# A change to a kernel

A Trainium2 kernel in raw Bass. Each change is traced through the code before it is run; then its result is given, and at the end why.

## The inputs

From the reference program:

~~~python
D_MODEL = 1024
BATCH = 1
SEQ = 512
DEPTH = 1
N_HEADS = 8
HEAD_DIM = 64
ATTN_WIDTH = N_HEADS * HEAD_DIM
KV_RANK = 128
IDX_HEADS = 8
IDX_DIM = 64
TOPK_MAX = 256
Q_BLOCK = 128
CHUNK = 128
GMLP_GROUPS = 4
GMLP_GROUP_DIM = 128
GMLP_WIDTH = GMLP_GROUPS * GMLP_GROUP_DIM
NUM_BUCKETS = 32
MAX_DISTANCE = 128
N_GROUPS = 4
EXPERTS_PER_GROUP = 8
N_EXPERTS = N_GROUPS * EXPERTS_PER_GROUP
TOP_K_INNER = 2
D_FF_EXPERT = 256
EPS = 1e-6
IN_SIZES = (ATTN_WIDTH, KV_RANK, IDX_HEADS * IDX_DIM, IDX_DIM, IDX_HEADS, GMLP_WIDTH, GMLP_WIDTH, D_MODEL, D_MODEL)
IN_COLS = ATTN_WIDTH + KV_RANK + IDX_HEADS * IDX_DIM + IDX_DIM + IDX_HEADS + 2 * GMLP_WIDTH + 2 * D_MODEL
DEPTH_2 = 2
N_HEADS_2 = 16
ATTN_WIDTH_2 = N_HEADS_2 * HEAD_DIM
DILATED_PATTERNS = ((128, 1), (512, 4), (2048, 16))
N_GROUPS_2 = len(DILATED_PATTERNS)
FOX_Q_BLOCK = 128
ROT_DIM = HEAD_DIM // 4
ROPE_THETA = 500000.0
D_FF = -(-8 * D_MODEL // (3 * 256)) * 256
RMS_EPS = 1e-6
NEG_INF = -1e30
def setup_inputs(seed=0):
    out = dict(first_inputs(seed))
    for name, value in second_inputs(seed + 1).items():
        if name != "x":
            out[name + "_2"] = value
    return out
def setup_inputs(seed=0):
    import zlib
    import numpy as np
    out = dict(_drawn_inputs(seed))
    spreads = {}
    factors = {'kv_norm_g': 4.367,
     'ln_v_g': 8.0,
     'ln_v_b': 5.228,
     'b_spatial': 8.0,
     'norm1_g': 3.17,
     'router_expert_b': 2.69,
     'final_norm_g': 4.301,
     'a_norm_2': 8.0,
     'b_norm_2': 6.675,
     'final_norm_2': 7.146,
     'ffn_norm_2': 5.805}
    for name, (base, spread) in spreads.items():
        noise = np.random.default_rng([zlib.crc32(name.encode()), seed]).standard_normal(out[name].shape)
        drawn = base * np.exp(spread * noise) if base else spread * noise
        out[name] = __import__('jax').numpy.asarray(drawn.astype(out[name].dtype))
    for name, factor in factors.items():
        out[name] = (out[name] * factor).astype(out[name].dtype)
    return out
~~~

## The kernel

This version passes the check below. Parts that the changes do not touch are left out, as marked.

~~~python
import concourse.bass as bass
from concourse import mybir
from contextlib import ExitStack
F32 = mybir.dt.float32
F32R = mybir.dt.float32r
I32 = mybir.dt.int32
ALU = mybir.AluOpType
ACT = mybir.ActivationFunctionType
AXX = mybir.AxisListType.X
P = 128
T = 512
NT = T // P
D = 1024
KD = D // P
HALF = 512
HH = 8
DH = 64
NE = 32
NG = 4
# ... lines 20 to 29 left out
R = 64
SLOTS = 50
TRIPS = SLOTS // 2 - 1
# ... lines 33 to 49 left out
B_DIL = 25
# ... lines 51 to 58 left out
QUAD = 4
NORM_IN, NORM_MOE, NORM_A, NORM_F0, NORM_B, NORM_F1 = range(6)
def two_blocks_kernel(nc, a):
    ctx = ExitStack()
    def at(name, kb, shape, dt=F32):
        return nc.alloc_sbuf_tensor_at(name, shape, dt, offset=int((kb + 16) * 1024))
    X = at("X", 1, [P, NT, D])
# ... lines 66 to 75 left out
    gg = small("gg", [P, KD])
    r12 = small("r12", [P, 2, NT])
    rstd2 = small("rstd2", [P, NT])
# ... lines 79 to 85 left out
    rms = small("rms", [P, NT])
    rstd = small("rstd", [P, NT])
    ids = small("ids", [P, 2 * NT], I32)
    gate_w = small("gate_w", [P, 2, NT])
# ... lines 90 to 98 left out
    rsum = small("rsum", [P, 32])
    rinv = small("rinv", [P, 32])
# ... lines 101 to 114 left out
    h_high = at("h_high", 77, [P, KD, T], F32R)
    h_low = at("h_low", 93, [P, KD, T], F32R)
    AR = 109
    xn = at("xn", AR + 80, [P, NT, D])
    band = at("band", AR + 16, [P, HH, BAND])
    qT = at("qT", AR, [P, 4, T])
    qi_first = at("qi_first", AR + 8, [P, 4, T], F32R)
    qi_last = at("qi_last", AR + 36, [P, 4, T], F32R)
    PT = at("PT", AR + 94, [P, 2, T])
# ... lines 124 to 126 left out
    KT = at("KT", AR + 8, [P, 4, T])
    V = at("V", AR + 24, [P, NT, HALF])
# ... lines 129 to 132 left out
    toep = at("toep", AR + 64, [P, HH, T])
# ... lines 134 to 141 left out
    idx_r = at("idx_r", AR + 80, [P, NT, T], F32R)
# ... lines 143 to 149 stand in the diff
    u_high = at("u_high", 9, [P, 4, T], F32R)
    w_uk = at("w_uk_s", 13, [P, HALF])
    w_uv = at("w_uv_s", 15, [P, HALF])
    g_wide = at("g_wide", AR + 72, [P, D])
# ... lines 154 to 190 left out
    xg = at("xg", 29, [R, 2, D])
# ... lines 192 to 196 left out
    het = at("het", AR + 87, [P, 2, R])
    y_out = at("y_out", AR + 88, [R, 2, D])
    y_in = at("y_in", AR, [P, 2, NT, D])
    gw1 = at("gw1", AR + 32, [P, D])
# ... lines 201 to 214 left out
    fqT = [at("fqT0", AR, [P, 2, T]), at("fqT1", AR + 12, [P, 2, T])]
    fkT = [at("fkT0", AR + 4, [P, 2, T]), at("fkT1", AR + 16, [P, 2, T])]
    fV = [at("fV0", AR + 8, [P, NT, QUAD * DH]), at("fV1", AR + 20, [P, NT, QUAD * DH])]
# ... lines 218 to 223 stand in the diff
    fw_split = at("fw_split", AR + 40.5, [P, KD, 32], F32R)
# ... lines 225 to 230 left out
    d_band = nc.dram_tensor("d_band", [HH, P * BAND], F32, kind="Internal").ap()
    d_rows = nc.dram_tensor("d_rows", [2 * T, D], F32, kind="Internal").ap()
# ... lines 233 to 239 stand in the diff
    TB = bank[4:6]
    SB = bank[6:8]
# ... lines 242 to 245 left out
    def sem(name):
        return ctx.enter_context(nc.semaphore(name))
# ... lines 248 to 263 left out
    phase_done = sem("phase_done")
# ... lines 265 to 268 left out
    nm_root = sem("nm_root")
    nm_rows = sem("nm_rows")
    turned = sem("turned")
    turn_high = sem("turn_high")
    turn_free = sem("turn_free")
# ... lines 274 to 301 left out
    at_scores = sem("at_scores")
# ... lines 303 to 312 stand in the diff
    at_done = sem("at_done")
# ... lines 314 to 356 left out
    m_down = sem("m_down")
# ... lines 358 to 363 stand in the diff
    dl_rot = sem("dl_rot")
# ... lines 365 to 404 left out
    tile_loaded = [tile0_loaded, tile1_loaded, tile2_loaded, tile3_loaded]
# ... lines 406 to 415 left out
    GROUP_ORDER = [1, 2, 0]
# ... lines 417 to 433 left out
    PICKS_AFTER = [2, 1, 2, 1, 2, 1, 2, 2, 1, 2] + [1, 1, 2] * 4 + [0, 0] + [1] * 4
    PICKS = [list(range(sum(PICKS_AFTER[:u]), sum(PICKS_AFTER[:u + 1]))) for u in range(33)]
    GATE_STEPS = [2] * 32
    FOX_STEPS = [4] * 8 + [3] * 8
    OUT_STEPS = [3] * 8 + [2] * 8
    GATE_ENDS = [KD * (i + 1) for i in range(8)]
    FOX_ENDS = [KD * (i + 1) for i in range(8)]
    OUT_ENDS = [4 * (i + 1) for i in range(8)] + [32 + 2 * (i + 1) for i in range(8)]
    AO_FILL = [("chunk", c) for c in range(4)] + [("first", h, t) for h in range(2) for t in range(NT)]
    AO_FILL.insert(10, ("tile", 0))
    AO_FILL += [("last", 0, 0), ("tile", 1), ("last", 1, 0), ("last", 0, 1), ("tile", 2), ("last", 1, 1),
                ("last", 0, 2), ("tile", 3), ("last", 1, 2), ("last", 0, 3), ("last", 1, 3)]
    AO_LENGTH = [4 if f[0] in ("first", "last") else 1 for f in AO_FILL]
    AO_ENDS = [sum(AO_LENGTH[:i + 1]) for i in range(len(AO_FILL))]
    AO_STEPS = [0, 0, 2, 2, 4, 4, 4, 4, 4, 4, 4, 5, 5, 5, 4, 4]
    def groups_after(steps, ends):
        done = [sum(steps[:u + 1]) for u in range(len(steps))] + [max(ends)]
        return [[i for i, e in enumerate(ends) if (done[u - 1] if u else 0) < e <= done[u]] for u in range(len(done))]
# ... lines 452 to 455 left out
        return OUT_LAST[g - 16] + (6, 2)
# ... lines 457 to 462 stand in the diff
        return t[:, chunk, tile:T:NT]
    @block.sync
    def _(sp):
# ... lines 466 to 472 left out
        def load_wide(n, w, k0, col):
            dst = shaped(raw, n % 2, 4)
            load(n, n % 2, [(dst[:, 2 * i:2 * i + 2, :],
                             by_k(w)[:, k0 + 2 * i:k0 + 2 * i + 2, col:col + 512]) for i in range(2)])
# ... lines 477 to 525 left out
        for half in range(2):
# ... lines 527 to 583 left out
        sp.dma_start(gw1[:, :], a["final_norm_g"].partition_broadcast(P)).then_inc(gains_loaded, 16)
# ... lines 585 to 589 left out
        next_down(2 * n_less2 + 1, 1)
# ... lines 591 to 602 stand in the diff
# ... lines 603 to 620 left out
        for v in range(6):
            for kind in range(3):
# ... lines 623 to 634 stand in the diff
                    if v % 3 == 2 and kind == 1 and kh == 0:
                        stored_rows(v // 3, 0)
                    if v == 3 and kind == 1 and kh == 0:
                        stored_sums(0)
                        stored_rows(0, 1)
        for half in range(2):
# ... lines 641 to 680 left out
# ... lines 681 to 687 stand in the diff
# ... lines 688 to 693 left out
        for kh in range(2):
# ... lines 695 to 698 left out
        for t in range(NT):
            sp.wait_ge(nm_rows, 7 * NT + t + 1)
# ... lines 701 to 703 left out
    def _(pe):
        def phase_mark():
            pe.drain().then_inc(phase_done, 1)
# ... lines 707 to 727 left out
        def keep_clock(n, place=SB[1], cols=512):
            for _ in range(n):
                pe.matmul(place[:, 0:cols], ident, cst[:, 0:cols], start=True, stop=True)
        chunk = [0]
        def turn(tiles):
            m = chunk[0]
            chunk[0] += 1
            if m >= 2:
                pe.wait_ge(turn_free, m - 1)
            for t, src in enumerate(tiles):
                last = pe.transpose(TB[m % 2][:, t * P:(t + 1) * P], src, ident)
            last.then_inc(turned, 1)
# ... lines 740 to 782 left out
        def tall(n, j0, before=None):
# ... lines 784 to 827 left out
        for kh in range(2):
# ... lines 829 to 840 left out
        unit = 0
# ... lines 842 to 881 left out
        pe.wait_ge(turn_free, chunk[0])
        pe.wait_ge(ix_relu, (NT - 1) * HH)
# ... lines 884 to 890 stand in the diff
                qt, h = divmod(u, heads)
                if u >= deep:
                    pe.wait_ge(at_max, base + u - deep + 2)
                for i in range(2):
                    rows = slice(DH * i, DH * i + DH)
                    pe.matmul(S3[i][:, 0:(qt + 1) * P], q_[rows, h // 2, qt * P:(qt + 1) * P],
                              k_[rows, h // 2, 0:(qt + 1) * P], start=True, stop=False)
                for i in range(2):
# ... lines 899 to 905 stand in the diff
                    last = pe.transpose(T3[u % deep][:, kt * P:(kt + 1) * P],
                                        sc_[:, u % 3, kt * P:(kt + 1) * P], ident)
# ... lines 908 to 930 stand in the diff
                for step in steps[first:first + each[u] + each[u + 1]]:
                    step()
# ... lines 933 to 939 stand in the diff
        pe.wait_ge(masks_made, 1)
        def late_gate(i, k):
# ... lines 942 to 950 left out
            last = pass3(G[2 + i % 2][:, :], (wh[:, k, cc], wl[:, k, cc]),
                         (h_high[:, k, :], h_low[:, k, :]), k == 0, k == KD - 1)
            if k == KD - 1:
                last.then_inc(in_out, 1)
        def picked(qt, h):
# ... lines 956 to 962 stand in the diff
        for b in range(4):
# ... lines 964 to 970 stand in the diff
                elif m == 1:
                    pe.wait_ge(at_done, NT)
                for k in range(4):
                    cc = slice(m * P, (m + 1) * P)
# ... lines 975 to 980 stand in the diff
            for kh in range(2):
                if half == 0:
                    pe.wait_ge(pj_low, 4 * kh + 4)
# ... lines 984 to 988 left out
                by_rows(B_WOUT + 2 * half + kh, 4, (merged_high[kh], merged_low[kh]), 0, 4, G, wait_free, wo_out,
# ... lines 990 to 992 left out
        pe.wait_ge(turn_free, chunk[0])
# ... lines 994 to 1029 left out
        m_gath = [m_gath0, m_gath1]
# ... lines 1031 to 1056 left out
        def down(j, b, uses, come=None):
# ... lines 1058 to 1064 left out
            pe.wait_ge(m_y, j + 1)
            for c in range(2):
# ... lines 1067 to 1074 stand in the diff
            rows_come(b, 1)
# ... lines 1076 to 1088 left out
        pe.wait_ge(m_he, 2 * n_trips)
        pe.matmul(SB[1][0:R, 0:R], ident[:, 0:R], ident[:, 0:R], start=True, stop=True)
# ... lines 1091 to 1098 stand in the diff
        def project(v, i, between=None):
            kind, q = divmod(i, 4)
            pair, kh = slot_parts(v, q)
# ... lines 1102 to 1125 left out
        def project_values(v, first, between=None):
# ... lines 1127 to 1179 left out
        first = chunk[0]
        first_turns(X, lambda n: pe.wait_ge(y_summed, n))
# ... lines 1182 to 1187 stand in the diff
            project(0, i)
        project_values(0, 8)
        unit0 = 32
        for v in range(6):
# ... lines 1192 to 1194 left out
            units = NT * per_tile
# ... lines 1196 to 1216 left out
            def times_values(u):
                t, q = divmod(u, per_tile)
                pe.wait_ge(at_copied, unit0 + u + 1)
                if q == 0:
                    pe.wait_ge(at_done, NT * (v + 1) + t - 1)
                for e in range(hu):
                    h = first_head(q, hu) + 2 * e
                    keys = ([t, t - 1] if t else [0, 0]) if g == 0 else [t]
                    for z, kt in enumerate(keys):
                        o = (e * len(keys) + z) * P
                        last = pe.matmul(G[t % 2][:, h * DH:(h + 1) * DH], dPT[:, u % 3, o:o + P],
                                         dV[:, v % 2, kt, h * DH:(h + 1) * DH], start=(z == 0), stop=(z == len(keys) - 1))
                if q == per_tile - 1:
                    last.then_inc(at_out, 1)
# ... lines 1231 to 1379 left out
        def diagonal(qt, h):
# ... lines 1381 to 1400 left out
        for r in range(4):
            pe.wait_ge(fo_evac, 8 * (r + 1))
            if r < 3:
# ... lines 1404 to 1415 stand in the diff
        for g in range(16, 24):
# ... lines 1417 to 1424 left out
    def _(act):
        def phase_mark():
            act.drain().then_inc(phase_done, 1)
# ... lines 1428 to 1430 left out
        def split_high(n, slot, uses):
            act.wait_ge(raw_loaded[slot], 32 * uses)
            act.activation(w_high[:, slot, :], raw[:, slot, :], ACT.Copy).then_inc(high_done, 1)
# ... lines 1434 to 1440 left out
        def norm_tile(q, t, ready, count):
            act.wait_ge(ready, count)
            act.activation(xn[:, t, :], X[:, t, :], ACT.Square, accum_out=ss[:, t:t + 1]).then_inc(nm_squares, 1)
            act.wait_ge(nm_squares, q + 1)
            act.activation(rms[:, t:t + 1], ss[:, t:t + 1], ACT.Sqrt, bias=eps_col[:, :], scale=1.0 / D)\
               .then_inc(nm_root, 1)
        def second_squares(t):
            act.wait_ge(nm_rows, 2 * NT + t + 1)
            act.activation(y_in[:, 1, t, :], xn[:, t, :], ACT.Square, accum_out=ss[:, t:t + 1]).then_inc(nm_squares, 1)
            act.wait_ge(nm_squares, 3 * NT + t + 1)
            act.activation(rms[:, t:t + 1], ss[:, t:t + 1], ACT.Sqrt, bias=eps_col[:, :], scale=1.0 / D)\
               .then_inc(nm_root, 1)
        def root_table():
            act.activation(eps_root[:, :], eps_col[:, :], ACT.Sqrt)
        chunk = [0]
        def turned_high(dst, scale=None):
            m = chunk[0]
            chunk[0] += 1
            act.wait_ge(turned, m + 1)
            kw = {} if scale is None else {"scale": scale}
            act.activation(dst, TB[m % 2][:, :], ACT.Copy, **kw).then_inc(turn_high, 1)
# ... lines 1462 to 1536 left out
        for m in range(4):
            act.wait_ge(kv_out, m + 1)
            act.activation(KT[:, m, :], G[m][:, :], ACT.Copy).then_inc(kv_copied, 1)
        phase_end(1)
# ... lines 1541 to 1547 stand in the diff
                act.wait_ge(at_turned, base + u + 1)
                act.activation(pt_[:, u % deep, 0:k], T3[u % deep][:, 0:k], ACT.Copy).then_inc(at_copied, 1)
            def unit(u):
                k = (u // heads + 1) * P
                act.wait_ge(at_max, base + u + 1)
                act.activation(sc_[:, u % 3, 0:k], sc_[:, u % 3, 0:k], ACT.Exp, bias=nmx[:, u:u + 1], scale=-1.0,
# ... lines 1554 to 1561 stand in the diff
                    empty(i)
                if u == NT * heads - 1:
# ... lines 1564 to 1571 stand in the diff
        def take_gate(i):
            act.wait_ge(in_out, 28 + i + 1)
            act.activation(gates[:, 8 + i, :], G[2 + i % 2][:, :], ACT.Copy).then_inc(in_evac, 1)
        def gate_blocks(i):
            if i % 2:
                ahead(B_GATES + 4 + i // 2)
            if 2 <= i < 6:
                act.wait_ge(gm_mul, i - 1)
                act.activation(u_high[:, i - 2, :], uT[:, i - 2, :], ACT.Copy).then_inc(gm_high, 1)
# ... lines 1581 to 1589 stand in the diff
            act.wait_ge(pj_sum, c + 1)
            act.activation(merged_high[c // 4][:, c % 4, :], gates[:, c, :], ACT.Copy).then_inc(pj_high, 1)
# ... lines 1592 to 1689 left out
        split_high(B_DIL, B_DIL % 2, B_DIL // 2 + 1)
# ... lines 1691 to 1706 stand in the diff
        phase_mark()
        def empty_pair(v, i):
            kind, q = divmod(i, 4)
            pair, kh = slot_parts(v, q)
            for t in (2 * pair, 2 * pair + 1) if kh else ():
# ... lines 1712 to 1716 left out
        def next_block(v, i):
            kind, q = divmod(i, 4)
            pair, kh = slot_parts(v, q)
# ... lines 1720 to 1724 left out
        def after_group(f):
            what = AO_FILL[f]
            if what[0] == "chunk":
                act.wait_ge(ao_out, f + 1)
                act.activation(h_high[:, what[1], :], G[2 + f % 2][:, :], ACT.Copy).then_inc(ao_high, 1)
            elif what[0] == "tile":
                act.wait_ge(ao_out, f + 1)
                act.activation(h_high[:, 4:8, what[1] * P:what[1] * P + P],
                               G[2 + f % 2][:, :].rearrange("p (k n) -> p k n", k=4), ACT.Copy).then_inc(ao_high, 1)
# ... lines 1734 to 1740 stand in the diff
        unit0 = 32
        for v in range(6):
# ... lines 1743 to 1747 left out
            units = NT * per_tile
            def copy(u):
                act.wait_ge(at_turned, unit0 + u + 1)
                act.activation(dPT[:, u % 3, :], TB[u % 2][:, :], ACT.Copy).then_inc(at_copied, 1)
# ... lines 1752 to 1755 left out
            def unit(u):
                act.wait_ge(at_max, unit0 + u + 1)
                for e in range(hu):
                    col = HH * (u // per_tile) + first_head(u % per_tile, hu) + 2 * e
                    last = act.activation(dsc[:, u % 3, e * w:(e + 1) * w], dsc[:, u % 3, e * w:(e + 1) * w],
                                          ACT.Exp, bias=nmx[:, col:col + 1], accum_out=sums[:, col:col + 1])
                last.then_inc(at_prob, 1)
                if g == 0 and u and u % per_tile == 0:
                    merge_weights(u // per_tile - 1)
                if g == 0 and u == units - 1:
                    merge_weights(NT - 1)
# ... lines 1767 to 1802 left out
            norm_tile(NT * 4 + t, t, ao_free, AO_FILL.index(("last", 1, t)) + 1)
# ... lines 1804 to 1850 left out
        def fox_blocks(r, i):
            if i in (1, 3, 7):
                ahead(B_FOX + 3 * r + min(i // 2, 2))
        def out_ahead(g):
# ... lines 1855 to 1861 left out
        act.activation(lgT[:, :], SB[0][0:32, :], ACT.Copy).then_inc(fo_high, 1)
# ... lines 1863 to 1865 left out
        act.activation(fe[:, :, :], fe[:, :, :], ACT.Ln, bias=ones_col[:, :]).then_inc(fo_l, 1)
# ... lines 1867 to 1883 stand in the diff
# ... lines 1884 to 1893 left out
    def _(dve):
        def phase_mark():
            dve.drain().then_inc(phase_done, 1)
# ... lines 1897 to 1899 left out
        steps = [0]
        def step(ins):
            steps[0] += 1
            ins.then_inc(dve_step, 1)
            dve.wait_ge(dve_step, steps[0])
        def mul(out, x, y):
            return dve.tensor_tensor(out=out, in0=x, in1=y, op=ALU.mult)
        def add(out, x, y):
            return dve.tensor_tensor(out=out, in0=x, in1=y, op=ALU.add)
        def sub(out, x, y):
            return dve.tensor_tensor(out=out, in0=x, in1=y, op=ALU.subtract)
        chunk = [0]
        highs = [0]
        def turned_low(dst, high, scale=None):
            m = chunk[0]
            chunk[0] += 1
            highs[0] += 1
            dve.wait_ge(turn_high, highs[0])
            if scale is None:
                last = sub(dst, TB[m % 2][:, :], high.bitcast(F32))
            else:
                last = dve.scalar_tensor_tensor(out=dst, in0=TB[m % 2][:, :], scalar=scale,
                                                in1=high.bitcast(F32), op0=ALU.mult, op1=ALU.subtract)
            last.then_inc(turn_free, 1)
# ... lines 1924 to 1928 left out
        def norm_tile(q, t, dst, wide=None, turned=False):
            dve.wait_ge(nm_root, q + 1)
            step(dve.reciprocal(rstd[:, t:t + 1], rms[:, t:t + 1]))
            if wide is None:
                last = dve.tensor_scalar(dst[:, t, :], X[:, t, :], rstd[:, t:t + 1], None, ALU.mult)
            elif turned:
                last = dve.scalar_tensor_tensor(out=dst[:, t, :].rearrange("p (k q) -> p q k", k=KD),
                                                in0=X[:, t, :].rearrange("p (q k) -> p q k", k=KD),
                                                scalar=rstd[:, t:t + 1],
                                                in1=wide[:, :].rearrange("p (q k) -> p q k", k=KD),
                                                op0=ALU.mult, op1=ALU.mult)
            else:
                last = dve.scalar_tensor_tensor(out=dst[:, t, :], in0=X[:, t, :], scalar=rstd[:, t:t + 1],
                                                in1=wide[:, :], op0=ALU.mult, op1=ALU.mult)
            last.then_inc(nm_rows, 1)
# ... lines 1944 to 2004 left out
        unit = 0
        for qt in range(1, NT):
# ... lines 2007 to 2051 left out
        for g in range(4):
# ... lines 2053 to 2055 left out
            add(sc[:, 0, :].rearrange("p (c i) -> p c i", c=NT), G[g][:, :].rearrange("p (c i) -> p c i", c=NT),
                bs_b[:, g, :].unsqueeze(1).broadcast_to([P, NT, P])).then_inc(gm_free, 1)
# ... lines 2058 to 2065 stand in the diff
                dve.wait_ge(at_scores, base + u + 1)
                if u >= 3:
# ... lines 2068 to 2093 stand in the diff
                pick_eight(2 + i // (TOPK // 8), i % (TOPK // 8))
            else:
# ... lines 2096 to 2106 stand in the diff
            dve.wait_ge(pj_high, c + 1)
            sub(merged_low[c // 4][:, c % 4, :], gates[:, c, :], merged_high[c // 4][:, c % 4, :].bitcast(F32))\
               .then_inc(pj_low, 1)
        for b in range(4):
            if b % 2 == 0:
                dve.wait_ge(late_sigmoid, 1 + b // 2)
            for m in range(4):
                c = 4 * (b // 2) + m
                dve.wait_ge(pj_out, 4 * b + m + 1)
                g = gates[:, KD + c if b % 2 == 0 else c, :]
# ... lines 2117 to 2124 stand in the diff
                merge(c)
# ... lines 2126 to 2172 left out
        groups = logit[:, :, 0:NG]
# ... lines 2174 to 2179 left out
        step(dve.scalar_tensor_tensor(out=el2[:, :, :], in0=oh[:, 0, :, :], scalar=NEG, in1=el[:, :, :],
                                      op0=ALU.mult, op1=ALU.add))
# ... lines 2182 to 2192 left out
        step(dve.scalar_tensor_tensor(out=more[:, :], in0=SB[1][0:NE, 0:steps_of], scalar=1.0 / R,
                                      in1=cst[0:NE, C_SLOT + 1:C_SLOT + T // R], op0=ALU.mult, op1=ALU.is_gt))
# ... lines 2195 to 2212 left out
        step(dve.scalar_tensor_tensor(out=cut7[:, :, :], in0=by_pair(posf).broadcast_to([P, 2 * NT, steps_of]),
                                      scalar=1.0 / R,
                                      in1=cst[:, C_SLOT + 1:C_SLOT + T // R].unsqueeze(1)
                                      .broadcast_to([P, 2 * NT, steps_of]), op0=ALU.mult, op1=ALU.is_ge))
        step(reduce(cut[:, :], cut7[:, :, :], ALU.add))
        step(dve.scalar_tensor_tensor(out=row_of[:, :], in0=cut[:, :], scalar=float(-R), in1=posf[:, :],
                                      op0=ALU.mult, op1=ALU.add))
        step(dve.tensor_tensor(out=row_hot[:, :, :],
                               in0=cst[:, C_SLOT:C_SLOT + R].unsqueeze(1).broadcast_to([P, 2 * NT, R]),
                               in1=by_pair(row_of).broadcast_to([P, 2 * NT, R]), op=ALU.is_equal))
# ... lines 2223 to 2226 left out
        step(dve.scalar_tensor_tensor(out=starts[:, :], in0=G[0][:, NE:2 * NE], scalar=float(NE - 1), in1=slots,
                                      op0=ALU.add, op1=ALU.subtract))
        places(over, starts[:, :])
        step(dve.scalar_tensor_tensor(out=over[:, :], in0=cut[:, :], scalar=1.0, in1=over[:, :],
                                      op0=ALU.min, op1=ALU.mult))
# ... lines 2232 to 2236 left out
        step(dve.tensor_tensor(out=slotf[:, :, :], in0=ends[0:1, :].unsqueeze(1).broadcast_to([1, SLOTS - NE, NE]),
                               in1=cst[0:1, C_SLOT:C_SLOT + SLOTS - NE].unsqueeze(2).broadcast_to([1, SLOTS - NE, NE]),
                               op=ALU.is_le))
# ... lines 2240 to 2253 left out
        m_gath = [m_gath0, m_gath1]
# ... lines 2255 to 2258 left out
        def inner(j, b):
# ... lines 2260 to 2265 left out
            mul(he[:, :], sg[:, :], gated[:, FE:2 * FE]).then_inc(m_he, 1)
# ... lines 2267 to 2269 left out
        def out(j, b, i):
            dve.wait_ge(m_down, j + 1)
# ... lines 2272 to 2278 stand in the diff
                out(j - 2, b, i)
# ... lines 2280 to 2282 left out
        dve.drain().then_inc(m_y, 1)
# ... lines 2284 to 2291 left out
        n_trips = dve.value_load(trips[0:1, 0:1], min_val=NE // 2, max_val=TRIPS)
# ... lines 2293 to 2311 left out
        dve.wait_ge(high_done, B_DIL + 1)
# ... lines 2313 to 2345 stand in the diff
            order = order_of(v)
# ... lines 2347 to 2361 left out
        def after_group(f):
# ... lines 2363 to 2366 left out
            elif what[0] == "tile":
                dve.wait_ge(ao_high, 4 + what[1] + 1)
                part = (slice(0, P), slice(4, 8), slice(what[1] * P, what[1] * P + P))
# ... lines 2370 to 2529 left out
        def add_fox(g):
# ... lines 2531 to 2536 left out
        out_groups = groups_after(OUT_STEPS, OUT_ENDS)
        for r in range(4):
            def decay(t, h, k):
# ... lines 2540 to 2554 stand in the diff
        for g in range(16, 24):
            add_fox(g)
# ... lines 2557 to 2565 left out
    def _(pool):
        def split_low(n, slot):
            pool.wait_ge(high_done, n + 1)
            for q in range(4):
                cols = slice(512 * q, 512 * q + 512)
# ... lines 2571 to 2603 left out
        m_gath = [m_gath0, m_gath1]
# ... lines 2605 to 2628 left out
        def step(j, b):
            pool.wait_ge(m_turned, j + 1)
            gather(j + 2, b, 2 * j + 1)
            pool.wait_ge(m_y, j - 1)
            scatter(j - 3, 1 - b, 2 * j + 2)
# ... lines 2634 to 2636 left out
        n_trips = pool.value_load(trips[0:1, 0:1], min_val=NE // 2, max_val=TRIPS)
# ... lines 2638 to 2734 left out
~~~

## The check

Each version is built for the chip and then run in the instruction-level simulator with its race detector on. The run must end, and the outputs must be finite and agree with the reference within bounds. A version can fail by a data race, a semaphore race, a deadlock, NaN or inf, wrong values, a read of memory that it has not written, or a refusal by the build. The simulator fills memory that was never written with NaN and refuses most reads of bytes that still belong to an earlier tile.

## Change 1, to the kernel above

~~~diff
--- before.py
+++ after.py
@@ -143,7 +143,7 @@
     sc = at("sc", AR + 88, [P, 3, T])
     misc = at("misc", AR + 92, [P, NT, 256])
     ws_t = at("ws_t", AR + 96, [P, 4, P])
-    o_t = at("o_t", 1, [P, 4, T])
+    o_tok = at("o_tok", 1, [P, NT, HALF])
     ckvT = at("ckvT", 9, [P, T])
     ki_high = at("ki_high", 11, [P, T], F32R)
     ki_low = at("ki_low", 1, [P, T], F32R)
@@ -218,6 +218,7 @@
     ncb = [at("ncb0", AR + 24, [P, QUAD, T]), at("ncb1", AR + 32, [P, QUAD, T])]
     o_high = at("o_high", AR + 40, [P, KD, T], F32R)
     o_low = at("o_low", AR + 56, [P, KD, T], F32R)
+    fo_tok = at("fo_tok", AR + 72, [P, NT, QUAD * DH])
     fsc = at("fsc", AR + 76, [P, 3, T])
     fPT = at("fPT", AR + 82, [P, 2, T])
     fw_raw = at("fw_raw", AR + 40, [P, KD, 16])
@@ -233,7 +234,6 @@
     d_y = nc.dram_tensor("d_y", [2 * T, D], F32, kind="Internal").ap()
     d_o = nc.dram_tensor("d_o", [2, T, D], F32, kind="Internal").ap()
     d_c = nc.dram_tensor("d_c", [16, T], F32, kind="Internal").ap()
-    d_r = nc.dram_tensor("d_r", [T], F32, kind="Internal").ap()
     d_ms = nc.dram_tensor("d_ms", [2, 2, 2, T, HH], F32, kind="Internal").ap()
     bank = [ctx.enter_context(nc.psum_tensor(f"bank{i}", [P, 512], F32)) for i in range(8)]
     G = bank[0:4]
@@ -303,10 +303,6 @@
     at_read = sem("at_read")
     at_max = sem("at_max")
     at_prob = sem("at_prob")
-    at_norm = sem("at_norm")
-    at_high = sem("at_high")
-    o_split_high = sem("o_split_high")
-    o_split_low = sem("o_split_low")
     at_turned = sem("at_turned")
     at_copied = sem("at_copied")
     at_out = sem("at_out")
@@ -358,6 +354,7 @@
     m_y = sem("m_y")
     m_idx = sem("m_idx")
     y_summed = sem("y_summed")
+    xg_free = sem("xg_free")
     row_moved = sem("row_moved")
     dl_out = sem("dl_out")
     dl_evac = sem("dl_evac")
@@ -457,6 +454,8 @@
     def ffn_part(r, half, i):
         part = 1 - i if r == 2 and half else i
         return 4 * part, min(4, FF_ROUNDS[r] - 4 * part)
+    R_MOVED = 16 * NT * NT
+    Y_COLS = [slice(0, 256), slice(256, 512), slice(512, D)]
     def tokens(t, chunk, tile, order):
         if order == 0:
             return t[:, chunk, tile * P:(tile + 1) * P]
@@ -591,12 +590,14 @@
         next_up(2 * n_less2 + 3, 1)
         next_down(2 * n_less2 + 2, 0)
         next_down(2 * n_less2 + 3, 1)
+        sp.wait_ge(xg_free, 1)
+        load_wide(B_DIL + 1, a["a_w_in_2"][0], 4, 3 * D * GROUP_ORDER[0])
         sp.wait_ge(phase_done, 3 * 6)
-        for t in range(NT):
+        for piece, cols in enumerate(Y_COLS):
             for k in range(2):
-                r = k * T + t * P
-                sp.dma_start(y_in[:, k, t, :], d_y[r:r + P, :]).then_inc(tile_loaded[t], 16)
-        load_wide(B_DIL + 1, a["a_w_in_2"][0], 4, 3 * D * GROUP_ORDER[0])
+                landed = tile_loaded[k if piece == 0 else piece + 1]
+                sp.dma_start(y_in[:, k, :, cols], d_y[k * T:(k + 1) * T, cols].rearrange("(t p) n -> p t n", p=P))\
+                  .then_inc(landed, 16)
         def dil_block(v, kind, kh):
             load_wide(B_DIL + (v * 3 + kind) * 2 + kh, a["a_w_in_2"][0], 4 * kh,
                       3 * D * group_of(v) + kind * D + HALF * (v // 3))
@@ -623,12 +624,13 @@
                 for kh in range(2):
                     if v or kind:
                         dil_block(v, kind, kh)
-                    if v == 0 and kind == 1 and kh == 0:
+                    if v == 0 and kind == 1 and kh == 1:
                         sp.wait_ge(nm_rows, 4 * NT)
-                        sp.dma_start(d_r.rearrange("(t p) -> p t", p=P), r12[:, 0, :],
-                                     allow_slow_non_contiguous=True).then_inc(row_moved, 16)
-                        sp.wait_ge(row_moved, 16)
-                        sp.dma_start(r12[:, 1, :], d_r.rearrange("(p t) -> p t", t=NT)).then_inc(row_moved, 16)
+                        for tile in range(NT):
+                            quarter = slice(P // NT * tile, P // NT * (tile + 1))
+                            for i in range(NT):
+                                sp.dma_start(r12[quarter, 1, i:i + 1], r12[i:P:NT, 0, tile:tile + 1],
+                                             allow_slow_non_contiguous=True).then_inc(row_moved, 16)
                     if v == 0 and kind == 2 and kh == 0:
                         sp.wait_ge(dl_out, NT)
                         sp.dma_start(X[:, :, :], xn[:, :, :]).then_inc(x_again, 16)
@@ -681,7 +683,7 @@
         fox_load(1, 0)
         sp.wait_ge(fo_row, 1)
         sp.dma_start(d_c, cT[:, :]).then_inc(row_moved, 16)
-        sp.wait_ge(row_moved, 48)
+        sp.wait_ge(row_moved, R_MOVED + 16)
         decay_rows(0)
         decay_rows(1)
         for r in range(1, 4):
@@ -884,7 +886,7 @@
         for t in range(NT):
             pe.matmul((SB + TB)[t][:, :], ckvT[:, t * P:(t + 1) * P], w_uv[:, :], start=True, stop=True)\
               .then_inc(kv_out, 1)
-        def attend(base, norms, tile0, q_, k_, v_, sc_, pt_, mask, steps, each, heads=HH, turns=0):
+        def attend(base, tile0, q_, k_, v_, sc_, pt_, mask, steps, each, heads=HH, turns=0):
             deep = 2
             units = NT * heads
             def scores(u):
@@ -899,7 +901,7 @@
                     cols, adds = mask(qt, h + i)
                     pe.matmul(S3[i][:, cols], ident_r[:, :], adds, start=False, stop=True).then_inc(at_scores, 1)
             def turn_probs(u):
-                pe.wait_ge(at_norm, norms + u + 1)
+                pe.wait_ge(at_prob, base + u + 1)
                 if u >= deep:
                     pe.wait_ge(at_copied, base + u - deep + 1)
                 for kt in range(u // heads + 1):
@@ -908,23 +910,22 @@
                 last.then_inc(at_turned, 1)
             def times_values(u):
                 qt, h = divmod(u, heads)
-                pe.wait_ge(at_copied, base + u + 2)
-                if h == 0 and tile0 + qt >= 2:
+                pe.wait_ge(at_copied, base + u + 1)
+                if h == 0 and qt >= 2:
                     pe.wait_ge(at_done, tile0 + qt - 1)
                 for kt in range(qt + 1):
-                    for i in range(2):
-                        last = pe.matmul(G[qt % 2][DH * i:DH * i + DH, h // 2 * P:(h // 2 + 1) * P],
-                                         v_[:, kt, (h + i) * DH:(h + i + 1) * DH], pt_[:, i, kt * P:(kt + 1) * P],
-                                         start=(kt == 0), stop=(kt == qt))
-                if h == heads - 2:
+                    last = pe.matmul(G[qt % 2][:, h * DH:(h + 1) * DH], pt_[:, u % deep, kt * P:(kt + 1) * P],
+                                     v_[:, kt, h * DH:(h + 1) * DH], start=(kt == 0), stop=(kt == qt))
+                if h == heads - 1:
                     last.then_inc(at_out, 1)
             def pair(u):
-                if u:
-                    times_values(u - 2)
                 turn_probs(u)
+                if u >= 1:
+                    times_values(u - 1)
                 turn_probs(u + 1)
                 if u + deep < units:
                     scores(u + deep)
+                times_values(u)
             scores(0)
             for u in range(0, units, 2):
                 first = sum(each[:u])
@@ -933,7 +934,7 @@
                 if u == 0 and turns:
                     pe.wait_ge(turn_free, turns)
                 pair(u)
-            times_values(units - 2)
+            times_values(units - 1)
             return steps[sum(each):]
         pe.wait_ge(kv_copied, 8)
         pe.wait_ge(turn_free, chunk[0])
@@ -956,7 +957,7 @@
             if h == 0:
                 pe.wait_ge(ix_masked, qt + 1)
             return slice(0, (qt + 1) * P), idx_r[:, qt, 0:(qt + 1) * P]
-        attend(0, 0, 0, qT, KT, V, sc, PT, picked,
+        attend(0, 0, qT, KT, V, sc, PT, picked,
                [lambda i=i, k=k: late_gate(i, k) for i in range(8) for k in range(KD)], GATE_STEPS)
         pe.wait_ge(g_done, 4)
         pe.wait_ge(in_evac, 32)
@@ -964,7 +965,7 @@
             block_ready(B_PROJ + b)
             wh, wl = weights((B_PROJ + b) % 2, 4)
             if b == 1:
-                pe.wait_ge(o_split_low, 4)
+                pe.wait_ge(turn_free, chunk[0])
             for m in range(4):
                 if b:
                     pe.wait_ge(pj_free, 4 * (b - 1) + m + 1)
@@ -975,6 +976,11 @@
                     mov = (u_high[:, k, :], u_low[:, k, :]) if b % 2 == 0 else (h_high[:, k, :], h_low[:, k, :])
                     last = pass3(G[PJ_BANK[b][m]][:, :], (wh[:, k, cc], wl[:, k, cc]), mov, k == 0, k == 3)
                 last.then_inc(pj_out, 1)
+                if b == 0 and m < 2:
+                    pe.wait_ge(at_done, NT)
+                    pe.wait_ge(at_copied, 32)
+                    for c in (2 * m, 2 * m + 1):
+                        turn([o_tok[:, t, c * P:(c + 1) * P] for t in range(NT)])
         phase_mark()
         phase_mark()
         for half in range(2):
@@ -1067,8 +1073,8 @@
                 for half in range(2):
                     if come and c + half == 2:
                         come()
-                    last = pe.matmul(G[2 + half][0:R, :], het[:, c, :], w[:, c, 512 * half:512 * half + 512],
-                                     start=(c == 0), stop=(c == 1))
+                    last = pe.matmul(G[2 + half][R * half:R * half + R, :], het[:, c, :],
+                                     w[:, c, 512 * half:512 * half + 512], start=(c == 0), stop=(c == 1))
             last.then_inc(m_down, 1)
         n_trips = pe.value_load(trips[0:1, 0:1], min_val=NE // 2, max_val=TRIPS)
         for b in range(2):
@@ -1091,8 +1097,8 @@
         turn_he()
         down(2 * n_trips - 1, 1, n_trips)
         phase_mark()
-        keep_clock(16)
-        pe.wait_ge(y_summed, 2)
+        keep_clock(11)
+        pe.wait_ge(y_summed, 1)
         keep_clock(1)
         phase_mark()
         phase_mark()
@@ -1182,6 +1188,8 @@
         for c in range(2, KD + 2):
             pe.wait_ge(turn_free, first + c - 1)
             first_four(c - 2)
+            if c in (2, 4):
+                pe.wait_ge(y_summed, 2 * NT if c == 2 else 3 * NT)
             if c < KD:
                 turn([X[:, t, c * P:(c + 1) * P] for t in range(NT)])
         for i in range(4, 8):
@@ -1404,12 +1412,14 @@
                 steps = [lambda i=i, k=k: project_fox(r + 1, i, k) for i in range(8) for k in range(KD)]
             else:
                 steps = [lambda g=g, i=i: out_fox(g, i) for g in range(16) for i in range(out_group(g)[3])]
-            rest = attend(96 + 16 * r, 32 + 16 * r, 28 + NT * r, fqT[r % 2], fkT[r % 2], fV[r % 2], fsc, fPT, diagonal,
+            rest = attend(96 + 16 * r, 28 + NT * r, fqT[r % 2], fkT[r % 2], fV[r % 2], fsc, fPT, diagonal,
                           steps, FOX_STEPS if r < 3 else OUT_STEPS, QUAD, chunk[0])
             for step in rest[:len(rest) // 2] if r == 3 else rest:
                 step()
             pe.wait_ge(at_done, 28 + NT * (r + 1))
             pe.wait_ge(at_copied, 96 + 16 * (r + 1))
+            for m in range(2):
+                turn([fo_tok[:, t, m * P:(m + 1) * P] for t in range(NT)])
         for step in rest[len(rest) // 2:]:
             step()
         pe.wait_ge(turn_free, chunk[0])
@@ -1541,7 +1551,7 @@
         for t in range(NT):
             act.wait_ge(kv_out, 5 + t)
             act.activation(V[:, t, :], (SB + TB)[t][:, :], ACT.Copy).then_inc(kv_copied, 1)
-        def attend(base, sc_, pt_, groups, empty, blocks, heads=HH, tile_high=None):
+        def attend(base, sc_, pt_, groups, empty, blocks, heads=HH):
             deep = 2
             def copy(u):
                 k = (u // heads + 1) * P
@@ -1554,8 +1564,6 @@
                                accum_out=rsum[:, u:u + 1]).then_inc(at_prob, 1)
                 if u:
                     copy(u - 1)
-                if tile_high and u > heads and u % heads == 1:
-                    tile_high(u // heads - 1)
             for u in range(NT * heads):
                 unit(u)
                 for i in groups[u]:
@@ -1564,8 +1572,6 @@
                     copy(u)
                 for i in groups[u]:
                     blocks(i)
-            if tile_high:
-                tile_high(NT - 1)
             for i in groups[NT * heads]:
                 empty(i)
                 blocks(i)
@@ -1581,9 +1587,8 @@
         attend(0, sc, PT, groups_after(GATE_STEPS, GATE_ENDS), take_gate, gate_blocks)
         act.wait_ge(in_evac, 32)
         act.activation(gates[:, 8:12, :], gates[:, 8:12, :], ACT.Sigmoid).then_inc(late_sigmoid, 1)
-        act.wait_ge(at_done, NT)
         for m in range(4):
-            act.activation(h_high[:, m, :], o_t[:, m, :], ACT.Copy).then_inc(o_split_high, 1)
+            turned_high(h_high[:, m, :])
         act.activation(gates[:, 12:16, :], gates[:, 12:16, :], ACT.Sigmoid).then_inc(late_sigmoid, 1)
         phase_mark()
         def merged(c):
@@ -1691,16 +1696,16 @@
         turned_he(2 * n_less2 + 3)
         root_table()
         phase_mark()
-        for t in range(NT - 1):
-            norm_tile(2 * NT + t, t, y_summed, t + 1)
-        phase_mark()
+        split_high(B_DIL + 1, (B_DIL + 1) % 2, (B_DIL + 1) // 2 + 1)
+        phase_mark()
+        first_after = {2: (0, 1), 3: (2,), 4: (3,)}
+        second_after = {4: (0,), 5: (1, 2), 7: (3,)}
         for c in range(KD):
             turned_high(h_high[:, c, :], gg[:, c:c + 1])
-            if c == 1:
-                norm_tile(2 * NT + NT - 1, NT - 1, y_summed, NT)
-                split_high(B_DIL + 1, (B_DIL + 1) % 2, (B_DIL + 1) // 2 + 1)
-            if 2 <= c < 2 + NT:
-                second_squares(c - 2)
+            for t in first_after.get(c, ()):
+                norm_tile(2 * NT + t, t, y_summed, 2 * NT + t + 1)
+            for t in second_after.get(c, ()):
+                second_squares(t)
             if c == 6:
                 half_read()
                 ahead(B_DIL)
@@ -1734,7 +1739,7 @@
             elif what[2] == NT - 1:
                 act.wait_ge(ao_out, f + 1)
                 ahead(B_AOUT + (0 if what[0] == "first" else 2) + what[1])
-        act.wait_ge(row_moved, 32)
+        act.wait_ge(row_moved, R_MOVED)
         for i in range(2, 12):
             empty_pair(0, i)
             next_block(0, i)
@@ -1867,17 +1872,14 @@
         for i in range(2, 8):
             empty_fox(0, i)
             fox_blocks(0, i)
-        def fox_high(r, t):
-            act.wait_ge(at_out, 28 + NT * r + t + 1)
-            act.activation(o_high[:, 2 * r:2 * r + 2, t * P:(t + 1) * P],
-                           G[t % 2][:, 0:2 * P].rearrange("p (m q) -> p m q", m=2), ACT.Copy).then_inc(at_high, 1)
         for r in range(4):
             if r < 3:
                 attend(96 + 16 * r, fsc, fPT, groups_after(FOX_STEPS, FOX_ENDS), lambda i: empty_fox(r + 1, i),
-                       lambda i: fox_blocks(r + 1, i), QUAD, lambda t: fox_high(r, t))
+                       lambda i: fox_blocks(r + 1, i), QUAD)
             else:
-                attend(96 + 16 * r, fsc, fPT, groups_after(OUT_STEPS, OUT_ENDS), lambda g: None, out_ahead, QUAD,
-                       lambda t: fox_high(r, t))
+                attend(96 + 16 * r, fsc, fPT, groups_after(OUT_STEPS, OUT_ENDS), lambda g: None, out_ahead, QUAD)
+            for m in range(2):
+                turned_high(o_high[:, 2 * r + m, :])
         phase_mark()
         root_table()
         for t in range(NT):
@@ -2058,8 +2060,14 @@
             dve.wait_ge(gm_free, g + 1)
             mul(uT[:, g, :], sc[:, 0, :], uT[:, g, :]).then_inc(gm_mul, 1)
         dve.wait_ge(gm_mul, 4)
-        def attend(base, tile0, sc_, bias, tile_end, groups=None, between=None, heads=HH):
+        def attend(base, tile0, sc_, bias, out, groups=None, between=None, heads=HH):
             deep = 2
+            def tile_end(t):
+                dve.wait_ge(at_out, tile0 + t + 1)
+                step(dve.reciprocal(rinv[:, heads * t:heads * t + heads], rsum[:, heads * t:heads * t + heads]))
+                mul(out[:, t, :].rearrange("p (h d) -> p h d", h=heads),
+                    G[t % 2][:, 0:heads * DH].rearrange("p (h d) -> p h d", h=heads),
+                    rinv[:, heads * t:heads * t + heads].unsqueeze(2).broadcast_to([P, heads, DH])).then_inc(at_done, 1)
             def unit(u):
                 t, h = divmod(u, heads)
                 k = (t + 1) * P
@@ -2068,26 +2076,15 @@
                     dve.wait_ge(at_turned, base + u - 2)
                 dve.tensor_tensor_reduce(sc_[:, u % 3, 0:k], S3[u % deep][:, 0:k], bias(t, h, k), 1.0, -TAKEN,
                                          ALU.add, ALU.min, nmx[:, u:u + 1]).then_inc(at_max, 1)
-            def normal(u):
-                k = (u // heads + 1) * P
-                dve.wait_ge(at_prob, base + u + 1)
-                step(dve.reciprocal(rinv[:, u:u + 1], rsum[:, u:u + 1]))
-                dve.tensor_scalar(sc_[:, u % 3, 0:k], sc_[:, u % 3, 0:k], rinv[:, u:u + 1], None, ALU.mult)\
-                   .then_inc(at_norm, 1)
-            def beside(u):
+                if h == 1 and t:
+                    tile_end(t - 1)
+            for u in range(NT * heads):
+                unit(u)
                 for i in groups[u] if groups else ():
                     between(i)
-            for u in range(0, NT * heads, 2):
-                unit(u)
-                unit(u + 1)
-                beside(u)
-                normal(u)
-                normal(u + 1)
-                if u and u % heads == 0:
-                    tile_end(u // heads - 1)
-                beside(u + 1)
             tile_end(NT - 1)
-            beside(NT * heads)
+            for i in groups[NT * heads] if groups else ():
+                between(i)
         dve.wait_ge(toep_loaded, 16 * HH)
         def beside(i):
             if i < 2 * TOPK // 8:
@@ -2096,11 +2093,7 @@
                 g = i - 2 * TOPK // 8
                 dve.wait_ge(gm_high, g + 1)
                 sub(u_low[:, g, :], uT[:, g, :], u_high[:, g, :].bitcast(F32)).then_inc(g_done, 1)
-        def tile_out(t):
-            dve.wait_ge(at_out, t + 1)
-            dve.tensor_copy(o_t[:, :, t * P:(t + 1) * P], G[t % 2][:, :].rearrange("p (m q) -> p m q", m=4))\
-               .then_inc(at_done, 1)
-        attend(0, 0, sc, lambda t, h, k: toep[:, h, T - k:T], tile_out, PICKS, beside)
+        attend(0, 0, sc, lambda t, h, k: toep[:, h, T - k:T], o_tok, PICKS, beside)
         def merge(c):
             dve.wait_ge(pj_free, 8 * (c // 4) + 4 + c % 4 + 1)
             add(gates[:, c, :], gates[:, c, :], gates[:, KD + c, :]).then_inc(pj_sum, 1)
@@ -2117,8 +2110,7 @@
                 mul(g, G[PJ_BANK[b][m]][:, :], g).then_inc(pj_free, 1)
                 if b == 0 and m < 2:
                     for i in (2 * m, 2 * m + 1):
-                        dve.wait_ge(o_split_high, i + 1)
-                        sub(h_low[:, i, :], o_t[:, i, :], h_high[:, i, :].bitcast(F32)).then_inc(o_split_low, 1)
+                        turned_low(h_low[:, i, :], h_high[:, i, :])
                 if b % 2 and m:
                     merge(c - 1)
             if b % 2:
@@ -2272,7 +2264,7 @@
             if not isinstance(i, int) or i:
                 dve.wait_ge(m_scat[b], 16 * i)
             dve.tensor_copy(y_out[:, b, 0:512], G[2][0:R, :])
-            dve.tensor_copy(y_out[:, b, 512:1024], G[3][0:R, :]).then_inc(m_y, 1)
+            dve.tensor_copy(y_out[:, b, 512:1024], G[3][R:2 * R, :]).then_inc(m_y, 1)
         def period(j, b, i=None):
             inner(j - 1, 1 - b)
             if i is not None:
@@ -2313,33 +2305,60 @@
         sub(w_low[:, B_DIL % 2, :], raw[:, B_DIL % 2, :], w_high[:, B_DIL % 2, :].bitcast(F32)).then_inc(low_done, 1)
         out(2 * n_less2 + 3, 1, n_less)
         for b in range(2):
+            dve.wait_ge(m_gath[b], 16 * n_trips + 16)
+            last = dve.tensor_copy(xg[:, b, 0:1], G[2][0:R, 0:1])
+        last.then_inc(xg_free, 1)
+        for b in range(2):
             dve.wait_ge(m_scat[b], 16 * n_trips)
             dve.tensor_copy(y_out[:, b, 0:1], G[2][0:R, 0:1])
-            dve.wait_ge(m_gath[b], 16 * n_trips + 16)
-            dve.tensor_copy(xg[:, b, 0:1], G[2][0:R, 0:1])
         phase_mark()
         dve.wait_ge(gains_loaded, 32)
         mul(gg[:, :], gcol[:, NORM_A, :], gcol[:, 6, :])
+        def weighted(k, t, cols):
+            return dve.scalar_tensor_tensor(out=X[:, t, cols], in0=y_in[:, k, t, cols], scalar=gate_w[:, k, t:t + 1],
+                                            in1=X[:, t, cols], op0=ALU.mult, op1=ALU.add)
+        def pair_sum(t, cols):
+            step(weighted(0, t, cols))
+            weighted(1, t, cols).then_inc(y_summed, 1)
+        def dil_low(c):
+            turned_low(h_low[:, c, :], h_high[:, c, :], gg[:, c:c + 1])
+        def first_rows(t):
+            dve.wait_ge(nm_root, 2 * NT + t + 1)
+            step(dve.reciprocal(rstd[:, t:t + 1], rms[:, t:t + 1]))
+            dve.scalar_tensor_tensor(out=xn[:, t, :], in0=X[:, t, :], scalar=rstd[:, t:t + 1], in1=gw1[:, :],
+                                     op0=ALU.mult, op1=ALU.mult).then_inc(nm_rows, 1)
+        dve.wait_ge(tile_loaded[0], 32)
         for t in range(NT):
-            dve.wait_ge(tile_loaded[t], 48)
-            step(dve.scalar_tensor_tensor(out=X[:, t, :], in0=y_in[:, 0, t, :], scalar=gate_w[:, 0, t:t + 1],
-                                          in1=X[:, t, :], op0=ALU.mult, op1=ALU.add))
-            dve.scalar_tensor_tensor(out=X[:, t, :], in0=y_in[:, 1, t, :], scalar=gate_w[:, 1, t:t + 1],
-                                     in1=X[:, t, :], op0=ALU.mult, op1=ALU.add).then_inc(y_summed, 1)
-        phase_mark()
-        dve.wait_ge(y_summed, NT)
-        for c in range(KD):
-            turned_low(h_low[:, c, :], h_high[:, c, :], gg[:, c:c + 1])
-            if 1 <= c <= NT:
-                t = c - 1
-                dve.wait_ge(nm_root, 2 * NT + t + 1)
-                step(dve.reciprocal(rstd[:, t:t + 1], rms[:, t:t + 1]))
-                dve.scalar_tensor_tensor(out=xn[:, t, :], in0=X[:, t, :], scalar=rstd[:, t:t + 1], in1=gw1[:, :],
-                                         op0=ALU.mult, op1=ALU.mult).then_inc(nm_rows, 1)
-            if c == KD - 1:
-                dve.wait_ge(nm_root, 4 * NT)
-                step(dve.reciprocal(rstd2[:, :], rms[:, :]))
-                mul(r12[:, 0, :], rstd[:, :], rstd2[:, :]).then_inc(nm_rows, NT)
+            last = weighted(0, t, Y_COLS[0])
+        step(last)
+        dve.wait_ge(tile_loaded[1], 32)
+        for t in range(NT):
+            weighted(1, t, Y_COLS[0]).then_inc(y_summed, 1)
+        dil_low(0)
+        dil_low(1)
+        dve.wait_ge(tile_loaded[2], 48)
+        for t in range(NT):
+            pair_sum(t, Y_COLS[1])
+        dve.wait_ge(tile_loaded[3], 48)
+        pair_sum(0, Y_COLS[2])
+        pair_sum(1, Y_COLS[2])
+        dil_low(2)
+        pair_sum(2, Y_COLS[2])
+        pair_sum(3, Y_COLS[2])
+        dve.wait_ge(y_summed, 3 * NT)
+        dil_low(3)
+        first_rows(0)
+        dil_low(4)
+        first_rows(1)
+        first_rows(2)
+        dil_low(5)
+        first_rows(3)
+        dil_low(6)
+        dil_low(7)
+        dve.wait_ge(nm_root, 4 * NT)
+        step(dve.reciprocal(rstd2[:, :], rms[:, :]))
+        mul(r12[:, 0, :], rstd[:, :], rstd2[:, :]).then_inc(nm_rows, NT)
+        phase_mark()
         phase_mark()
         stored = [dl_stored0, dl_stored1]
         def rotate(v, kind):
@@ -2540,15 +2559,12 @@
                 if t == 0 and h == 0:
                     dve.wait_ge(fo_ncb[r % 2], 16 * (r // 2 + 1))
                 return ncb[r % 2][:, h, 0:k]
-            def fox_low(t):
-                dve.wait_ge(at_high, NT * r + t + 1)
-                part = (slice(0, P), slice(2 * r, 2 * r + 2), slice(t * P, (t + 1) * P))
-                sub(o_low[part], G[t % 2][:, 0:2 * P].rearrange("p (m q) -> p m q", m=2), o_high[part].bitcast(F32))\
-                   .then_inc(at_done, 1)
             if r < 3:
-                attend(96 + 16 * r, 28 + NT * r, fsc, decay, fox_low, None, None, QUAD)
+                attend(96 + 16 * r, 28 + NT * r, fsc, decay, fo_tok, None, None, QUAD)
             else:
-                attend(96 + 16 * r, 28 + NT * r, fsc, decay, fox_low, out_groups[:-1] + [out_groups[-1][:-2]], add_fox, QUAD)
+                attend(96 + 16 * r, 28 + NT * r, fsc, decay, fo_tok, out_groups[:-1] + [out_groups[-1][:-2]], add_fox, QUAD)
+            for m in range(2):
+                turned_low(o_low[:, 2 * r + m, :], o_high[:, 2 * r + m, :])
         for g in out_groups[-1][-2:]:
             add_fox(g)
         phase_mark()
~~~

### Trace

1. The diff, in order.
- `o_t` becomes `o_tok` `[P, NT, HALF]` at 1. `fo_tok` is new at AR+72.
- `d_r`, `at_norm`, `at_high` and `o_split_*` go. `xg_free`, `R_MOVED` and `Y_COLS` are new.
- SP: the `B_DIL + 1` load moves before `wait_ge(phase_done, 3 * 6)`. The y loads are cut by columns. The `r12` move becomes 16 direct DMAs. The last `row_moved` wait is `R_MOVED + 16`.
- PE: `attend` puts tokens on partitions, and turns of `o_tok` and `fo_tok` are added. `down` puts half 1 on partitions 64 to 127 of `G[3]`. There are new `y_summed` waits.
- ACT: `tile_high` and `fox_high` go, and `turned_high` replaces them. `split_high(B_DIL + 1)` now stands between two `phase_mark()` calls, and the norms move into the turn loop.
- DVE: `tile_end` divides by the sums, `normal` goes, `xg_free` is raised, the y sums run by column piece, and one phase mark moves.

2. Space. `o_tok` is 4·512·4 = 8 KiB at 1..9, the bytes of the old `o_t`. `fo_tok` is 4·256·4 = 4 KiB at AR+72..76. `o_low` ends at 56+16 = AR+72 and `fsc` begins at AR+76, so it fits exactly between the two.

3. `r12` move. Each of the 16 DMAs sends 32 values from `r12[i:P:NT, 0, tile]` to partitions 32·tile.., column i. Token tile·128 + i + 4j must land where 4p + column equals it, so p = 32·tile + j and column i, as written. The total is 16·16 = 256 = `R_MOVED`, and ACT waits for all of it. The later `d_c` store makes 272 = `R_MOVED + 16`. These counts agree.

4. Attention. Does `times_values(u-1)` read copied probabilities? It waits `at_copied >= base + u`, and `copy(u-1)` follows the exp of unit u on ACT. At u = 8, PE runs `turn_probs(8)`, then `times_values(7)`, which raises `at_out`. DVE waits for that in `tile_end(0)` at unit 9, and the scores of units 8 and 9 were issued in pair 6. There is no cycle. At qt = 2, h = 0 the wait is `at_done >= tile0 + 1`, raised at unit 9, before unit 16. At the end `times_values(31)` gives the fourth `at_out`. `rinv` covers 8·4 = 32 columns. Each PSUM group is started and finished before the next in its bank starts.

5. `down`. `G[3][64:128]` has M = 64 from partition 64. DVE reads `G[3][R:2 * R]`, the same rows. By the Trainium skill's page on PSUM, `first_mm` clears bits in the written quadrants only, so `c == 0` starts and `c == 1` adds correctly.

6. y pieces. Before this, each `tile_loaded` holds 16 (the old wait was 48 after two loads of 16). Piece 0 adds 16 to [0] and 16 to [1], and the waits are 32 and 32. Pieces 1 and 2 add 32 to [2] and to [3], and the waits are 48. `y_summed` goes 4, 8, 12. PE turns chunks 2 and 3 after 8, and chunks 4 to 7 after 12. Chunks 0 and 1 need columns 0..255, which piece 0 covers; the body of `first_turns` is left out.

7. Norms. ACT waits 9, 10, 11 and 12 on `y_summed` for tiles 0 to 3, each after the last piece of its tile. `nm_squares` runs 9..12 and then 13..16, because the `first_after` entry at c = 4 comes before `second_after`. `second_squares(0)` waits `nm_rows >= 9`, raised by `first_rows(0)` after `dil_low(3)`. DVE's `dil_low(4)` needs ACT's c = 4 copy, made before ACT blocks. `first_rows(1)` and `first_rows(2)` precede `dil_low(5)`, and ACT makes the c = 5 copy before it asks for them. At c = 7 the copy precedes `second_squares(3)`. The order closes.

8. Phase marks around the y load. SP waits `phase_done >= 18`, one counter raised by PE, ACT and DVE. In the version before, the sixth mark of each must be the one ending the expert phase: PE's next mark follows a `y_summed` wait, which itself needs the y DMAs behind this wait, and DVE's mark after the `m_scat` waits is what protects `d_y` and the arena. PE, ACT and DVE each stood blocked on data from those DMAs before a seventh mark. So 18 could mean only 6 + 6 + 6.

9. After the change, does something still hold back ACT's seventh mark? ACT runs `root_table()`, `phase_mark()` (sixth), `split_high(B_DIL + 1, ...)`, `phase_mark()` (seventh). `split_high` waits only on `raw_loaded[slot] >= 32 * uses`. That load is issued after `sp.wait_ge(xg_free, 1)` and before SP's wait for 18. `xg_free` is raised by DVE after the `m_gath` waits, but before the loop `dve.wait_ge(m_scat[b], 16 * n_trips)` and before DVE's sixth mark. No link runs from DVE's sixth mark, or from SP's wait, to ACT's seventh mark.

10. With numbers: PE has 6 marks (its sixth follows the last `down`), ACT has 7, and DVE has 5 while it waits for the scatters. The sum is 18, and SP passes. It can then read `d_y` with the last scatters in flight and write `y_in`. In the other order DVE's sixth mark makes 18 and ACT's makes 19. Different increments can meet the same wait. The scatter time against two load DMAs plus a split decides which, but the missing ordering exists on every schedule.

11. PE's seventh mark still follows `y_summed >= 1`, which follows the y DMAs, so it is ordered. DVE's seventh mark is later still. Only ACT's is loose. The moved load overwrites raw slot 0, and if that slot shares bytes with `xg`, the `m_gath` waits and dummy writes ahead of `xg_free` cover the gathers.

12. Weighing. Attention, the `r12` move, the column pieces and the turn loop close in the printed lines. The phase counter does not: ACT's seventh mark is unordered with SP's wait for 18. A detector that looks for ambiguous increments should name that wait first. A data race on `d_y` is its consequence on some schedules only. The forecast is a semaphore race on `phase_done`.

Verdict before the run: it fails with a semaphore race (chance of passing: 10 in 100).

### Result

The version failed with a semaphore race.

~~~text
SemaphoreRace: Activation (I-11881) increments semaphore 116:phase_done from 18 to 19 and is not ordered after SP (I-622)'s wait for it >= 18, which can be met by PE (I-3328) (incremented it to 17), DVE (I-14492) (incremented it to 18) and also by DVE (I-14492) (incremented it to 18) and this update: on hardware the wait may pass after either.
~~~

## Trying a fix

Steps 9 and 10 found this fault. Activation (I-11881) is ACT's seventh mark, raising `phase_done` from 18 to 19; SP (I-622) is the `3 * 6` wait; DVE (I-14492) takes it to 18 after PE (I-3328) makes 17. ACT's mark needs an order behind that wait.

~~~diff
--- before.py
+++ after.py
@@ -1698,4 +1698,5 @@
         phase_mark()
         split_high(B_DIL + 1, (B_DIL + 1) % 2, (B_DIL + 1) // 2 + 1)
+        act.wait_ge(y_summed, 1)
         phase_mark()
         first_after = {2: (0, 1), 3: (2,), 4: (3,)}
~~~

`y_summed` can reach 1 only after the y DMAs, which SP issues after its wait for 18, so ACT's seventh mark follows that wait. DVE's first sums need nothing from ACT beyond its sixth mark, so no cycle arises, and every total stays. The early load and split still stand ahead of the wait; if their buffers share bytes with live expert tiles in left-out lines, a hidden data race could show. Chance of passing: 82 in 100.

The patched version passed the check.

The pass confirms that the one added wait closes the reported race and that the printed and left-out lines hide no second fault the check finds; the patched version was not run on a chip. It cures the fault. An order behind the marks that the wait counts would also have closed the race; an order behind the wait itself is not the only way. The early load and split stay. ACT's next `turned_high` needs a turn that PE makes only after its own `y_summed` wait.

## Why change 1 failed

The message rests on this rule: an increment that is not ordered after a wait for at least a count, nor after the increments that the wait counted, may help to meet it. Before the change, three `norm_tile` calls waiting on `y_summed` stood between ACT's two marks, and `y_summed` follows SP's y loads, which stand behind the wait.

A chip would be harmed on some timings: SP could read `d_y` before the last scatters land, and the Trainium skill's DMA page gives only completion semaphores as order between DMAs. No run shown here produced wrong data.

The trace in hindsight. The forecast was right. Steps 9 and 10 decided it and hold. The message's second way to meet the wait leaves out PE's mark, where step 10 leaves out DVE's; the loose increment is the same one, and the early read of `d_y` belongs to the case of step 10. The numbering of the sixth marks in step 8 was inferred, since the earlier marks are left out; the increment from 18 to 19 agrees with it. Step 6 left the body of `first_turns` open, and step 11 was conditional on where `raw` lies. The patched version keeps both of those parts and passes the check.

To carry over. When a load is moved ahead of a wait on a phase counter shared by several engines, check for each engine that its next mark still comes after that wait, or after the marks that the wait counts. An engine whose only remaining dependence is the moved load can stand in for another's missing mark.
